# A change to a kernel

A Trainium2 kernel in Tile for eight cores. Each change is traced through the code before it is run; then its result is given, and at the end why.

## The inputs

From the reference program:

~~~python
D_MODEL = 1024
BATCH = 1
SEQ = 512
DEPTH = 2
GRID_W = 64
CTX_LEN = 256
HEAD_DIM = 64
GQA_Q_HEADS = 8
GQA_KV_HEADS = 2
GQA_GROUP = GQA_Q_HEADS // GQA_KV_HEADS
DIFF_HEADS = 4
DIFF_V_DIM = 2 * HEAD_DIM
CONV_CH = 512
CONV_WIDTH = 31
D_FF = -(-8 * D_MODEL // (3 * 256)) * 256
Q_BLOCK = 128
ROPE_THETA = 10000.0
EPS = 1e-6
ATTN_SCALE = HEAD_DIM ** -0.5
GQA_Q_W = GQA_Q_HEADS * HEAD_DIM
GQA_KV_W = GQA_KV_HEADS * HEAD_DIM
DIFF_QK_W = DIFF_HEADS * 2 * HEAD_DIM
DIFF_V_W = DIFF_HEADS * DIFF_V_DIM
CONV_IN_W = 2 * CONV_CH
IN_WIDTHS = (GQA_Q_W, GQA_KV_W, GQA_KV_W, DIFF_QK_W, DIFF_QK_W, DIFF_V_W, CONV_IN_W)
D_IN = sum(IN_WIDTHS)
IN_OFFSETS = tuple(int(v) for v in np.cumsum(IN_WIDTHS)[:-1])
N_BRANCH = 3
kernel_name = "hybrid_gqa_diffattn_conformer_prefix_dit"
~~~

The reference program's inputs, by name, type and shape, before any split over the cores:

~~~text
x: bfloat16 [1, 512, 1024]
c: bfloat16 [1, 1024]
ctx: bfloat16 [1, 256, 1024]
c_ctx: bfloat16 [1024]
w_mod: bfloat16 [2, 1024, 6144]
b_mod: bfloat16 [2, 6144]
g_norm1: bfloat16 [2, 1024]
w_in: bfloat16 [2, 1024, 3328]
w_gate: bfloat16 [2, 1024, 3072]
b_gate: bfloat16 [2, 3072]
g_q_gqa: bfloat16 [2, 64]
g_k_gqa: bfloat16 [2, 64]
g_q_diff: bfloat16 [2, 64]
g_k_diff: bfloat16 [2, 64]
lambda_q1: bfloat16 [2, 64]
lambda_k1: bfloat16 [2, 64]
lambda_q2: bfloat16 [2, 64]
lambda_k2: bfloat16 [2, 64]
g_subln: bfloat16 [2, 128]
w_dw: bfloat16 [2, 31, 512]
b_dw: bfloat16 [2, 512]
g_conv_ln: bfloat16 [2, 512]
b_conv_ln: bfloat16 [2, 512]
w_a: bfloat16 [2, 512, 1024]
w_b: bfloat16 [2, 512, 1024]
w_c: bfloat16 [2, 512, 1024]
w_out: bfloat16 [2, 1024, 1024]
g_norm2: bfloat16 [2, 1024]
w_ffn_in: bfloat16 [2, 1024, 5632]
w_ffn_out: bfloat16 [2, 2816, 1024]
~~~

## The kernel

This version passes the check below. Parts that the changes do not touch are left out, as marked.

~~~python
import math
import ml_dtypes
import numpy as np
from concourse import bass, mybir
AF = mybir.ActivationFunctionType
ALU = mybir.AluOpType
AX = mybir.AxisListType
BF = mybir.dt.bfloat16
F32 = mybir.dt.float32
I32 = mybir.dt.int32
FR = mybir.dt.float32r
G8 = [list(range(8))]
W8 = ("core_a", "core_b", "hbm")
EPS = 1e-6
D = 1024
NT = 768
CT = 256
FF = 2816
FS = 352
def input_shard_spec():
    return {
        "x": (None, None, W8),
# ... lines 23 to 35 left out
def _rope_table():
    t = np.arange(512)
    row, col = (t // 64).astype(np.float32), (t % 64).astype(np.float32)
    inv = (10000.0 ** (-np.arange(16, dtype=np.float32) / 16)).astype(np.float32)
    ang = np.stack([row[:, None] * inv, col[:, None] * inv], axis=1)
    c, s = np.cos(ang), np.sin(ang)
    cc = np.stack([c, c], axis=2).reshape(512, 64)
    ss = np.stack([-s, s], axis=2).reshape(512, 64)
    return np.concatenate([cc, ss], axis=1).astype(np.float32)
def kernel(tc, ins, outs):
    Kernel(tc, ins, outs).run()
class Kernel:
    def __init__(self, tc, ins, outs):
        self.tc, self.nc, self.ins, self.out = tc, tc.nc, ins, outs[0]
        self.cm = None
        self.recent = []
    def open_block(self, name, sems, bufs, skip=0):
        if self.cm is not None:
            self.cm.__exit__(None, None, None)
        self.r = {k: pool.tile(shape, dt, name=f"r_{name}_{k}", **kw) for k, (pool, shape, dt, kw) in bufs.items()}
        self.cm = self.tc.collective(
            replica_groups=G8, shared_outs=[t[:] for t in self.r.values()], sems=sems + skip, stream=name
        )
        self.cc = self.cm.__enter__()
        self.free = list(self.cc.sems)[skip:]
    def close_block(self):
        self.cm.__exit__(None, None, None)
        self.cm = None
    def send(self, *transfers):
        sem = self.free.pop(0)
        tot = 0
        for dst, src, pat, sizes in transfers:
            tot += self.cc.remote_dma_broadcast_einops(dst, src, remote_sem=sem, repeat=pat, sizes=sizes)
        self.cc.wait_inc(sem, tot, acquire=[t[0] for t in transfers])
    def load(self, out, in_, pace=None):
        nc = self.nc
        if pace is not None:
            if len(self.recent) >= pace:
                nc.sync.keepalive_nop([nc.sync.lower_ap(self.recent[-pace])])
            self.recent.append(out)
        nc.sync.dma_start(out=out, in_=in_)
    def fence(self, ap):
        self.nc.sync.keepalive_nop([self.nc.sync.lower_ap(ap)])
    def psA(self):
        return self.pA.tile([128, 2, 512], F32, name="psA", tag="A")
    def psS(self):
        return self.pS.tile([128, 512], F32, name="psS", tag="S")
    def psT(self):
        return self.pS.tile([128, 1024], BF, name="psT", tag="S")
    def warm(self, n):
        ps = self.psS()
        for _ in range(n):
            self.nc.tensor.matmul(ps[:], lhsT=self.idb[:], rhs=self.wsrc[:], start=True, stop=True)
    def rsqrt(self, v, n, eps):
        y = self.sb.tile([128, n], F32, name="rs_y", tag=f"rs_y{n}", bufs=3)
        x = self.sb.tile([128, n], F32, name="rs_x", tag=f"rs_x{n}", bufs=3)
        self.nc.gpsimd.tensor_scalar(out=x[:], in0=v, scalar1=eps, scalar2=None, op0=ALU.add)
        self.nc.gpsimd.tensor_tensor(out=y[:], in0=x[:], in1=self.mhalf[:, 0:n], op=ALU.pow)
        return y
    def run(self):
# ... lines 96 to 101 left out
        ):
            with tc.sbuf_pool(name="p0", bufs=1) as self.ph:
                self.setup()
                list(self.mods(0, [0, 1]))
                self.weights0()
                self.stagger(self.norm_b(0, 0, c, f"sr{c}", f"hT{c}") for c in range(3))
                self.warm(10)
                self.setup2()
                self.project(0)
                att = self.attention(0)
                next(att)
            with tc.sbuf_pool(name="p1", bufs=1, reuse_waits="tile") as self.ph:
                self.recent = []
                self.weights2(0)
                self.tab1 = self.tables(1)
                next(self.tab1)
                self.weights3(0)
                self.weights1()
                self.wmod(1, [0, 1, 2])
                list(att)
                self.ffn_phase(0)
                self.project(1)
                list(self.attention(1))
                self.ffn_phase(1)
    def open_b0(self):
        sb = self.sb
        b = {f"sr{c}": (sb, [128, 8, 2], F32, {"tag": f"sr{c}"}) for c in range(3)}
        b.update({f"hT{c}": (self.ph, [128, 8, CT], FR, {}) for c in range(3)})
        self.open_block("b0", 6, b, skip=40)
    def open_attn(self, l):
        sb = self.sb
        lat = l == 1
        chunks = (1, 2) if lat else (0, 1, 2)
        b = {}
        if not lat:
            b["csr0"] = (sb, [128, 8, 4], F32, {"tag": "csr0"})
        b["csr1"] = (sb, [128, 8, 8], F32, {"tag": "csr1"})
        for c in chunks:
            b[f"og{c}"] = (sb, [128, 4, CT], BF, {"tag": f"og{c}"})
            b[f"od{c}"] = (sb, [128, 8, 128], BF, {"tag": f"od{c}"})
            b[f"oc{c}"] = (sb, [128, 4, CT], BF, {"tag": f"oc{c}"})
        b["sh"] = (sb, [128, 8, 4], BF, {"tag": "sh"})
        self.open_block(f"at{l}", (len(chunks) * 3 + (2 if lat else 3)), b)
    def open_ffn(self, l):
        sb, ph = self.sb, self.ph
        chunks = (1, 2) if l else (0, 1, 2)
        b = {}
        for c in chunks:
            b[f"m{c}"] = (ph, [128, 8, CT], BF, {"tag": f"hT{c}_0"})
            b[f"sr{c}"] = (sb, [128, 8, 2], F32, {"tag": f"sr{c}"})
            b[f"h{c}"] = (ph, [128, 8, CT], BF, {"tag": f"hT{c}_1"})
        for c in chunks[:2]:
            b[f"f{c}"] = (ph, [128, 2, 8, CT], BF, {"tag": "hr", "bufs": 2})
            b[f"fb{c}"] = (ph, [128, 6, CT], BF, {"tag": "hrb", "bufs": 3})
        n = len(chunks) * 3 + 6
        if l:
            b["x1"] = (ph, [128, 8, 2, 128], BF, {"tag": "hT0_0"})
            b["x2"] = (ph, [128, 8, 2, 128], BF, {"tag": "hT0_1"})
            n += 2
        self.open_block(f"ff{l}", n, b)
    def open_next(self):
        sb, ph = self.sb, self.ph
        b = {f"f2{k}": (ph, [128, 8, CT], BF, {"tag": f"hT{k}_1"}) for k in range(2)}
        b["fb2"] = (ph, [128, 6, CT], BF, {"tag": "hrb", "bufs": 3})
        for c in range(3):
            b[f"sr{c}"] = (sb, [128, 8, 2], F32, {"tag": f"sr{c}"})
            b[f"hT{c}"] = (ph, [128, 8, CT], BF, {"tag": f"hT{c}_0"})
        self.open_block("nx", 9, b)
    def shift_send(self, l):
        nc, sb = self.nc, self.sb
        t = sb.tile([128, 2, 2], BF, name=f"shs{l}")
        m = self.mod[l][:, 3, :]
        nc.vector.tensor_copy(t[:, 0], m)
        nc.vector.tensor_tensor(out=t[:, 1], in0=m, in1=t[:, 0], op=ALU.subtract)
        self.sh = self.r["sh"]
        self.send((self.sh[:], t[:].rearrange("p v s -> p (v s)"), "R p f -> S p R f", None))
    def shift_bias(self, l):
# ... lines 179 to 188 left out
        fb = self.fb = self.sb.tile([128, 6, 2], F32, name=f"fb{l}")
# ... lines 190 to 193 left out
    def setup(self):
        nc, sb, ins = self.nc, self.sb, self.ins
# ... lines 196 to 202 left out
        W = self.W = [{}, {}]
        self.idb = sb.tile([128, 128], BF, name="idb")
        load(self.idb[:], idb_d[:, :])
        xin = self.ph.tile([128, 6, 128], BF, name="xin")
        load(xin[:, 0:2, :], ins["ctx"][0].rearrange("(b p) f -> p b f", p=128))
        load(xin[:, 2:6, :], ins["x"][0].rearrange("(b p) f -> p b f", p=128))
        cin = self.ph.tile([16, 128], BF, name="cin")
        load(cin[0:8, :], ins["c"][0].rearrange("(k p) -> k p", p=128))
        load(cin[8:16, :], ins["c_ctx"].rearrange("(k p) -> k p", p=128))
        vrow = self.ph.tile([16, 128], BF, name="vrow")
# ... lines 213 to 215 left out
        self.idf = sb.tile([128, 128], F32, name="idf")
        load(self.idf[:], idf_d[:, :])
        self.wmod(0, [0, 1])
        self.onesb = sb.tile([128, 1], BF, name="onesb")
        nc.vector.memset(self.onesb[:], 1.0)
        onesf = self.ph.tile([128, 192], F32, name="onesf0")
        nc.gpsimd.memset(onesf[:], 0.0)
        nc.gpsimd.memset(onesf[:, 64:192], 1.0)
        self.onesr = sb.tile([128, 128], FR, name="onesr")
        nc.vector.tensor_copy(self.onesr[:], onesf[:, 64:192])
        self.half = sb.tile([128, 2, 128], FR, name="half")
# ... lines 227 to 230 left out
        self.mhalf = sb.tile([128, 10], F32, name="mhalf")
        nc.gpsimd.memset(self.mhalf[:], -0.5)
        self.wsrc = sb.tile([128, 512], BF, name="wsrc")
        nc.vector.memset(self.wsrc[:], 0.0)
        self.mask2 = sb.tile([128, 2], F32, name="mask2")
# ... lines 236 to 238 left out
        self.xf = sb.tile([128, NT], F32, name="xf")
# ... lines 240 to 247 left out
        cth = self.ph.tile([16, 128], F32, name="cth")
        nc.scalar.activation(out=cth[:], in_=cin[:], func=AF.Tanh, scale=0.5)
        csil = self.ph.tile([16, 2, 128], BF, name="csil")
        nc.vector.scalar_tensor_tensor(out=cth[:], in0=cth[:], scalar=1.0, in1=cin[:], op0=ALU.add, op1=ALU.mult)
        nc.vector.tensor_scalar_mul(out=cth[:], in0=cth[:], scalar1=0.5)
        nc.vector.tensor_copy(csil[:, 0], cth[:])
        nc.vector.tensor_tensor(out=csil[:, 1], in0=cth[:], in1=csil[:, 0], op=ALU.subtract)
        self.cT = sb.tile([128, 8, 4], BF, name="cT")
# ... lines 256 to 264 left out
        self.vec = sb.tile([128, 90], F32, name="vec")
        nc.vector.tensor_copy(self.vec[:, 0:16], pv[:, 0:16])
        self.mod = [sb.tile([128, 6, 2], F32, name=f"mod{l}") for l in range(2)]
        self.aa = [sb.tile([128, 2, 2], F32, name=f"aa{l}") for l in range(2)]
        self.gtm = [sb.tile([128, 2, 2], F32, name=f"gtm{l}") for l in range(2)]
    def setup_loads(self):
        nc, sb, ins = self.nc, self.sb, self.ins
# ... lines 272 to 275 left out
        vrow2 = self.ph.tile([6, 128], BF, name="vrow2")
        load(vrow2[0:6, :], ins["b_gate"].rearrange("l (q n) -> (l q) n", q=3)[:, bass.ds(pid * 128, 128)])
        vrow3 = self.ph.tile([68, 2, 64], BF, name="vrow3")
# ... lines 279 to 283 left out
    def setup2(self):
        nc, sb, ins = self.nc, self.sb, self.ins
# ... lines 286 to 288 left out
        gsub = self.ph.tile([128, 2, 128], BF, name="gsub")
        load(gsub[:], ins["g_subln"][:, :].partition_broadcast(128))
        lamt = self.ph.tile([128, 4, 2, 64], BF, name="lamt")
# ... lines 292 to 295 left out
        self.idr = sb.tile([128, 128], FR, name="idr")
        nc.vector.tensor_copy(self.idr[:], self.idf[:])
        self.k0 = sb.tile([64, NT], FR, name="k0")
        self.q0 = sb.tile([64, NT], FR, name="q0")
        self.kd = sb.tile([128, NT], FR, name="kd")
        self.qd = sb.tile([128, 384], FR, name="qd")
        self.vg = sb.tile([128, 6, 64], BF, name="vg")
        self.vd = sb.tile([128, 6, 128], BF, name="vd")
        self.ul = sb.tile([128, 512 + 30], BF, name="ul")
        self.uc = sb.tile([128, 256 + 30], BF, name="uc")
        for t, n in ((self.ul, 512), (self.uc, 256)):
            nc.vector.memset(t[:, 0:15], 0.0)
            nc.vector.memset(t[:, 15 + n :], 0.0)
        self.setup3 = lambda: self._setup3(vrow2, vrow3, gsub, lamt)
    def _setup3(self, vrow2, vrow3, gsub, lamt):
        nc, sb = self.nc, self.sb
# ... lines 312 to 316 left out
        wh = sb.tile([128, 62], F32, name="wh")
        nc.vector.tensor_scalar_mul(out=wh[:], in0=self.vec[:, 28:90], scalar1=0.5)
        id2 = sb.tile([128, 64], F32, name="id2")
        nc.vector.tensor_tensor(out=id2[:], in0=self.idf[:, 0:64], in1=self.idf[:, 64:128], op=ALU.add)
        self.wh, self.id2 = wh, id2
        self.hb = sb.tile([128, 6], F32, name="hb")
        nc.vector.tensor_scalar_mul(out=self.hb[:], in0=self.vec[:, 16:22], scalar1=0.5)
        self.lnh = sb.tile([128, 4], F32, name="lnh")
        nc.vector.tensor_scalar_mul(out=self.lnh[:], in0=self.vec[:, 24:28], scalar1=0.5)
        yield
        self.wd = [self.build_wd(0)]
        yield
        self.gsubs, self.nlam = [], []
        init = [0.8 - 0.6 * math.exp(-0.3 * l) for l in range(2)]
        lp = self.ph.tile([128, 2, 2, 64], F32, name="lp")
        ld = self.ph.tile([128, 2, 2], F32, name="ld")
        for l in range(2):
            gsl = sb.tile([128, 128], F32, name=f"gsl{l}")
            nc.gpsimd.tensor_scalar(out=gsl[:], in0=gsub[:, l, :], scalar1=1.0 - init[l], scalar2=None, op0=ALU.mult)
            self.gsubs.append(gsl)
            for i in range(2):
                nc.gpsimd.tensor_tensor(out=lp[:, l, i], in0=lamt[:, 2 * i, l], in1=lamt[:, 2 * i + 1, l], op=ALU.mult)
        yield
        nc.vector.tensor_reduce(
# ... lines 341 to 343 left out
        for l in range(2):
            nl = sb.tile([128, 1], F32, name=f"nl{l}")
            nc.gpsimd.tensor_tensor(out=nl[:], in0=ld[:, l, 1:2], in1=ld[:, l, 0:1], op=ALU.subtract)
            nc.gpsimd.tensor_scalar(out=nl[:], in0=nl[:], scalar1=-init[l], scalar2=None, op0=ALU.add)
            self.nlam.append(nl)
    def wmod(self, l, qs):
        W = self.W[l].setdefault("mod", {})
        src = self.ins["w_mod"][l].rearrange("(k p) (q n) -> q p k n", p=128, q=6)
        for q in qs:
            W[q] = self.ph.tile([128, 8, 128], BF, name=f"wmod{l}_{q}", tag="wst", bufs=4 if l == 0 else 3)
            self.load(W[q][:], src[q][:, :, bass.ds(self.spid * 128, 128)], pace=3)
    def win_cols(self, l):
        win = self.ins["w_in"][l].rearrange("(k p) n -> p k n", p=128)
        p, sh, skv = self.spid, self.spid // 2, self.spid // 4
        col = lambda o, n: win[:, :, bass.ds(o, n)]
        return {
            "gq": col(p * 64, 64),
# ... lines 361 to 368 left out
    def gate_cols(self, l):
        wg = self.ins["w_gate"][l].rearrange("(k p) (q n) -> q p k n", p=128, q=3)
        return [wg[q][:, :, bass.ds(self.spid * 128, 128)] for q in range(3)]
    def weights0(self):
        nc, w, ph = self.nc, self.W[0], self.ph
        w["qkv"] = ph.tile([128, 8, 448], FR, name="wqkv0")
        w["dq"] = ph.tile([128, 8, 128], FR, name="wdq0")
        w["cv"] = ph.tile([128, 8, 128], FR, name="wcv0")
        w["g"] = ph.tile([128, 3, 8, 128], FR, name="wg0")
        c = self.win_cols(0)
        def stage(dst, *srcs):
            st = ph.tile([128, 8, 128], BF, name="wst", tag="wst", bufs=4)
            o = 0
            for s in srcs:
                n = s.shape[-1]
                self.load(st[:, :, o : o + n], s, pace=3)
                o += n
            return lambda: nc.scalar.copy(dst, st[:, :, 0:o])
        via = lambda *a: stage(*a)()
        q = w["qkv"]
        via(q[:, :, 0:128], c["gq"], c["gk"])
# ... lines 390 to 394 left out
        self.cast_cv = stage(w["cv"][:], c["ca"], c["cg"])
        self.cast_g = lambda: [stage(w["g"][:, i], s) for i, s in enumerate(self.gate_cols(0))]
    def weights1(self):
        w, ph = self.W[1], self.ph
        w["qkv"] = ph.tile([128, 8, 448], BF, name="wqkv1")
        w["dq"] = ph.tile([128, 8, 128], BF, name="wdq1")
        w["cv"] = ph.tile([128, 8, 128], BF, name="wcv1")
        w["g"] = ph.tile([128, 3, 8, 128], BF, name="wg1")
        c = self.win_cols(1)
        o = 0
        for nm in ("gq", "gk", "dk", "gv", "dv"):
            n = c[nm].shape[-1]
            self.load(w["qkv"][:, :, o : o + n], c[nm], pace=2)
            o += n
    def weights1b(self):
        w, c = self.W[1], self.win_cols(1)
        self.load(w["dq"][:], c["dq"], pace=1)
        self.load(w["cv"][:, :, 0:64], c["ca"], pace=1)
        self.load(w["cv"][:, :, 64:128], c["cg"], pace=1)
    def weights1c(self):
        w = self.W[1]
        for i, s in enumerate(self.gate_cols(1)):
            self.load(w["g"][:, i], s, pace=3)
    def weights2(self, l):
        w, ins = self.W[l], self.ins
        for nm in ("w_a", "w_b", "w_c"):
            t = w[nm] = self.ph.tile([128, 4, 128], BF, name=f"{nm}{l}", tag=nm)
            if nm == "w_b":
                self.load(t[:], ins[nm][l].rearrange("(h p) n -> p h n", p=128), pace=3)
            else:
                src = ins[nm][l].rearrange("(R a b) n -> a R b n", R=8, a=4)
                for a in range(4):
                    self.load(t[:, a, :], src[a], pace=3)
        w["out"] = self.ph.tile([128, 8, 128], BF, name=f"wout{l}", tag="wout")
        self.load(w["out"][:], ins["w_out"][l].rearrange("(k p) n -> p k n", p=128), pace=3)
    def weights3(self, l):
        w, ins = self.W[l], self.ins
        fin = ins["w_ffn_in"][l].rearrange("(k p) n -> p k n", p=128)
        w["fi"] = self.ph.tile([128, 8, 2, FS], BF, name=f"wfi{l}", tag="wfi")
        self.load(w["fi"][:, :, 0, :], fin[:, :, bass.ds(self.spid * FS, FS)], pace=3)
        self.load(w["fi"][:, :, 1, :], fin[:, :, bass.ds(self.spid * FS + FF, FS)], pace=3)
        w["fo"] = self.ph.tile([128, 8, 2, 128], BF, name=f"wfo{l}", tag="wfo")
        w["fo2"] = self.ph.tile([128, 6, 128], BF, name=f"wfo2{l}", tag="wfo2")
# ... lines 438 to 443 left out
    def tables(self, l):
        nc, sb, ph = self.nc, self.sb, self.ph
        rr = ph.tile([128, 6, 128], F32, name="rr", tag="mm", bufs=2)
        gg = ph.tile([128, 2, 4, 64], F32, name="gg", tag="mm", bufs=2)
        gb = ph.tile([128, 4, 64], BF, name="gb", tag="gb")
# ... lines 449 to 458 left out
            nc.vector.tensor_scalar_mul(out=gs[:, i], in0=gb[:, i], scalar1=0.125 if i in (0, 3) else 1.0)
        gv = gs.rearrange("p i (a h f) -> p (i a) h f", h=2, f=16)
        gw = gsw.rearrange("p i (a h f) -> p (i a) h f", h=2, f=16)
        for h in range(2):
            nc.vector.tensor_copy(gw[:, :, h, :], gv[:, :, 1 - h, :])
        CG = sb.tile([128, 2, 10, 64], F32, name=f"CG{l}", tag="CG")
        SG = sb.tile([128, 2, 10, 64], F32, name=f"SG{l}", tag="SG")
        GC = sb.tile([128, 10, 64], F32, name=f"GC{l}", tag="GC")
        self.CG, self.SG, self.GC = CG, SG, GC
        tys = (0, 1, 2, 2)
        Gv = GC[:, 0:8, :].rearrange("p (b h) d -> p b h d", b=2)
        for hd, ty in enumerate(tys):
            nc.vector.tensor_copy(Gv[:, :, hd, :], gs[:, ty, :].unsqueeze(1).to_broadcast([128, 2, 64]))
        nc.vector.tensor_copy(GC[:, 8:10, :], gs[:, 3, :].unsqueeze(1).to_broadcast([128, 2, 64]))
        yield
        for T, o, g in ((CG, 0, gs), (SG, 64, gsw)):
            for c in range(2):
                tab = rt[:, 2 * c : 2 * c + 2, o : o + 64]
                Tv = T[:, c, 0:8, :].rearrange("p (b h) d -> p b h d", b=2)
                for hd, ty in enumerate(tys):
                    nc.vector.tensor_tensor(
                        out=Tv[:, :, hd, :], in0=tab, in1=g[:, ty, :].unsqueeze(1).to_broadcast([128, 2, 64]), op=ALU.mult
                    )
                nc.vector.tensor_tensor(
                    out=T[:, c, 8:10, :],
                    in0=rtd[:, c, o : o + 64].unsqueeze(1).to_broadcast([128, 2, 64]),
                    in1=g[:, 3, :].unsqueeze(1).to_broadcast([128, 2, 64]),
                    op=ALU.mult,
                )
                yield
    def build_wd(self, l):
        wd = self.sb.tile([128, 31, 64], BF, name=f"wd{l}", tag="wd")
        self.nc.vector.tensor_tensor(
            out=wd[:],
            in0=self.id2[:].unsqueeze(1).to_broadcast([128, 31, 64]),
            in1=self.wh[:, l * 31 : (l + 1) * 31].unsqueeze(2).to_broadcast([128, 31, 64]),
            op=ALU.mult,
        )
        return wd
    def mods(self, l, qs):
        nc = self.nc
        q0, n = qs[0], len(qs)
        pm = self.psS()
        for i, q in enumerate(qs):
            for k in range(8):
                nc.tensor.matmul(
                    pm[:, 4 * i : 4 * i + 4], lhsT=self.W[l]["mod"][q][:, k, :], rhs=self.cT[:, k, :], start=(k == 0), stop=(k == 7)
                )
        yield
        m = self.mod[l]
        mv = m[:, q0 : q0 + n, :]
        pv = pm[:, 0 : 4 * n].rearrange("p (q v s) -> p q v s", v=2, s=2)
        nc.vector.tensor_tensor(
            out=mv, in0=pv[:, :, 0, :], in1=self.vec[:, l * 6 + q0 : l * 6 + q0 + n].unsqueeze(2).to_broadcast([128, n, 2]), op=ALU.add
        )
        nc.vector.tensor_tensor(out=mv, in0=pv[:, :, 1, :], in1=mv, op=ALU.add)
        if 1 in qs:
            self.scale_col(l, 0)
        if 4 in qs:
            self.scale_col(l, 1)
        for i, q in ((0, 2), (1, 5)):
            if q in qs:
                nc.vector.tensor_scalar_mul(out=self.gtm[l][:, i, :], in0=m[:, q, :], scalar1=0.5)
        yield
    def scale_col(self, l, i):
        nc = self.nc
        nc.vector.tensor_scalar(
            out=self.aa[l][:, i, :],
            in0=self.mod[l][:, 1 + 3 * i, :],
            scalar1=1.0,
            scalar2=self.vec[:, 12 + 2 * i + l : 13 + 2 * i + l],
            op0=ALU.add,
            op1=ALU.mult,
        )
    def norm_a(self, i, c, key):
        nc, sb = self.nc, self.sb
        xs = self.xf[:, c * CT : (c + 1) * CT]
        sq = sb.tile([128, CT], BF, name="sq", tag="sq", bufs=2)
        nc.scalar.activation(out=sq[:], in_=xs, func=AF.Square, scale=1.0 / 32)
        ps = self.psS()
        for b in range(2):
            nc.tensor.matmul(ps[:, b : b + 1], lhsT=sq[:, b * 128 : (b + 1) * 128], rhs=self.onesb[:], start=True, stop=True)
        st = sb.tile([128, 2], F32, name="st", tag="st", bufs=3)
        nc.vector.tensor_copy(st[:], ps[:, 0:2])
        self.send((self.r[key][:], st[:], "R p f -> S p R f", None))
    def norm_b(self, l, i, c, key, dst):
        nc, sb = self.nc, self.sb
        s = 1 if c == 0 else 0
        xs = self.xf[:, c * CT : (c + 1) * CT]
        ss = sb.tile([128, 2], F32, name="ss", tag="ss", bufs=3)
        nc.vector.tensor_reduce(out=ss[:], in_=self.r[key][:].rearrange("p r b -> p b r"), axis=AX.X, op=ALU.add)
        rs = self.rsqrt(ss[:], 2, EPS)
        yield
        dg = sb.tile([128, 2, 128], FR, name="dg", tag="dg", bufs=2)
        for b in range(2):
            nc.vector.tensor_scalar(out=dg[:, b], in0=self.idf[:], scalar1=rs[:, b : b + 1], scalar2=None, op0=ALU.mult)
        pb = self.psS()
        nc.tensor.matmul(pb[:, 0:CT], lhsT=self.onesr[:], rhs=dg[:].rearrange("p b t -> p (b t)"), start=True, stop=True)
        yield
        hf = sb.tile([128, CT], F32, name="hf", tag="hf")
        nc.vector.scalar_tensor_tensor(
            out=hf[:], in0=xs, scalar=self.aa[l][:, i, s : s + 1], in1=pb[:, 0:CT], op0=ALU.mult, op1=ALU.mult
        )
        wide = l == 0 and i == 0
        ho = sb.tile([128, CT], FR if wide else BF, name="ho", tag="ho", bufs=3)
        nc.vector.tensor_scalar(out=ho[:], in0=hf[:], scalar1=self.mod[l][:, 3 * i, s : s + 1], scalar2=None, op0=ALU.add)
        self.send((self.r[dst][:], ho[:], "R p f -> S p R f", None))
        yield
    def stagger(self, gens, warm=0):
        gens = list(gens)
        n = len(gens)
        for t in range(n + 2):
            if warm:
                self.warm(warm)
            for i in range(n - 1, -1, -1):
                if 0 <= t - i < 3:
                    next(gens[i])
    def qkv_mm(self, l, c, hT, queries):
        nc, sb, ph, w = self.nc, self.sb, self.ph, self.W[l]
        ps = self.psA()
        for b in range(2):
            lt = lambda k: hT[:, k, b * 128 : (b + 1) * 128]
            for k in range(8):
                nc.tensor.matmul(
# ... lines 583 to 589 left out
        if queries:
            n = 10
            if l == 0:
                hq = ph.tile([128, 8, 128], FR, name="hq", tag="hq")
# ... lines 594 to 603 left out
    def qkv_post(self, l, c, ps, n):
        nc, sb, ph = self.nc, self.sb, self.ph
        pf = ps[:].rearrange("p a b -> p (a b)")
        pq = pf[:, 0 : n * 64]
        d3 = lambda a: a.rearrange("p (n d) -> p n d", d=64)
        sc = ph.tile([128, 3, 640], F32, name="sc", tag="hr", bufs=2)
        nc.scalar.activation(out=sc[:, 0, 0 : n * 64], in_=pq, func=AF.Square, scale=0.125)
# ... lines 611 to 613 left out
        ss = sb.tile([128, n], F32, name="qss", tag=f"qss{n}", bufs=2)
# ... lines 615 to 617 left out
        xn = sc[:, 0, 0 : n * 64]
        nc.vector.tensor_tensor(out=d3(xn), in0=d3(pq), in1=rs[:].unsqueeze(2).to_broadcast([128, n, 64]), op=ALU.mult)
        mm = ph.tile([128, 2, 640], FR, name="mm", tag="mm", bufs=2)
        m1, t2 = mm[:, 0], mm[:, 1]
        tab = self.GC[:] if c == 0 else self.CG[:, c - 1]
        nc.vector.tensor_tensor(out=d3(m1[:, 0 : n * 64]), in0=d3(xn), in1=tab[:, 0:n, :], op=ALU.mult)
        parts = [m1]
        if c:
            v = lambda a: a.rearrange("p (g h f) -> p g h f", h=2, f=16)
            sg = self.SG[:, c - 1].rearrange("p n d -> p (n d)")
            for h in range(2):
                nc.vector.tensor_tensor(
                    out=v(t2[:, 0 : n * 64])[:, :, h, :],
                    in0=v(xn)[:, :, 1 - h, :],
                    in1=v(sg[:, 0 : n * 64])[:, :, h, :],
                    op=ALU.mult,
                )
            parts.append(t2)
        yield parts
    def qkv_tr(self, l, c, parts, queries):
# ... lines 638 to 652 left out
    def conv_in(self, l, c, hT):
        nc, sb, w = self.nc, self.sb, self.W[l]
        ps = self.psS()
        for k in range(8):
            nc.tensor.matmul(ps[:, 0:CT], lhsT=w["cv"][:, k, :], rhs=hT[:, k, :], start=(k == 0), stop=(k == 7))
        tg = sb.tile([64, CT], F32, name="cvt", tag="cvt")
# ... lines 659 to 661 left out
        for h in range(2):
            nc.vector.scalar_tensor_tensor(
                out=u[64 * h : 64 * h + 64, o : o + CT], in0=tg[:], scalar=1.0, in1=ps[0:64, 0:CT], op0=ALU.add, op1=ALU.mult
            )
    def conv_unit(self, l, lat):
        nc, sb = self.nc, self.sb
        u = self.ul if lat else self.uc
        hs = 256 if lat else 128
        nb = hs // 128
        wd = self.wd[l]
        ps = [self.psS(), self.psS()]
        for tt in range(16):
            for r in range(2):
# ... lines 675 to 677 left out
                for h in range(2):
                    nc.tensor.matmul(
                        ps[r][64 * h : 64 * h + 64, 0:hs],
                        lhsT=wd[64 * r : 64 * r + 64, t, :],
                        rhs=u[64 * r : 64 * r + 64, h * hs + t : h * hs + t + hs],
                        start=(tt == 0),
# ... lines 684 to 686 left out
        y = sb.tile([128, 2, hs], F32, name="cy", tag=f"cy{int(lat)}")
# ... lines 688 to 697 left out
        st = sb.tile([128, 2 * n], F32, name="cst", tag="cst", bufs=2)
# ... lines 699 to 704 left out
        ss = sb.tile([128, 2, n], F32, name="css", tag="css", bufs=2)
# ... lines 706 to 708 left out
        var = sb.tile([128, n], F32, name="cvar", tag="cvar", bufs=2)
        nc.gpsimd.tensor_tensor(out=var[:], in0=ss[:, 0], in1=ss[:, 0], op=ALU.mult)
        nc.gpsimd.tensor_tensor(out=var[:], in0=ss[:, 1], in1=var[:], op=ALU.subtract)
        nc.gpsimd.tensor_scalar(out=var[:], in0=var[:], scalar1=0.0, scalar2=None, op0=ALU.max)
        rs = self.rsqrt(var[:], n, EPS)
        rm = sb.tile([128, n], F32, name="crm", tag="crm", bufs=2)
        nc.gpsimd.tensor_tensor(out=rm[:], in0=ss[:, 0], in1=rs[:], op=ALU.mult)
        yield 1
        yield 1
        pb = self.psS()[:].rearrange("p (v t) -> p v t", v=2)
        for v, sc in enumerate((rs, rm)):
            if v:
                yield 1
            dg = sb.tile([128, 4, 128], FR, name="cdg", tag="cdg")
            for j in range(n):
                nc.vector.tensor_scalar(out=dg[:, (j % 2) * nb + j // 2], in0=self.idf[:], scalar1=sc[:, j : j + 1], scalar2=None, op0=ALU.mult)
            for h in range(2):
                nc.tensor.matmul(
# ... lines 727 to 733 left out
        z = sb.tile([128, hs], F32, name="cz", tag="cz")
        gl, bl = self.lnh[:, l : l + 1], self.lnh[:, 2 + l : 3 + l]
        nc.vector.scalar_tensor_tensor(out=z[:], in0=y[:, 0], scalar=gl, in1=pb[:, 0, 0:hs], op0=ALU.mult, op1=ALU.mult)
        nc.vector.scalar_tensor_tensor(out=z[:], in0=pb[:, 1, 0:hs], scalar=gl, in1=z[:], op0=ALU.mult, op1=ALU.subtract)
        th = sb.tile([128, hs], F32, name="cth2", tag="cth2")
        nc.scalar.activation(out=th[:], in_=z[:], func=AF.Tanh, scale=-1.0, bias=bl)
        nc.scalar.activation(out=z[:], in_=z[:], func=AF.Identity, scale=-1.0, bias=bl)
        yield 1
        o = sb.tile([128, hs], BF, name="co", tag="co", bufs=2)
        nc.vector.scalar_tensor_tensor(out=o[:], in0=th[:], scalar=1.0, in1=z[:], op0=ALU.add, op1=ALU.mult)
        pat = "R (a b) f -> S (R b) a f"
        if lat:
# ... lines 746 to 750 left out
    def score(self, q, k, nkey):
        nc, sb = self.nc, self.sb
        ps = self.psA()
        pf = ps[:].rearrange("p a b -> p (a b)")
        for s0 in range(0, nkey, 512):
            s1 = min(nkey, s0 + 512)
            nc.tensor.matmul(pf[:, s0:s1], lhsT=q, rhs=k[:, s0:s1], start=True, stop=True)
        return pf[:, 0:nkey]
    def rowmax(self, pf):
        mx = self.sb.tile([128, 1], F32, name="mx", tag="mx", bufs=4)
        self.nc.vector.reduce_max(mx[:], pf, axis=AX.X, negate=True)
        return mx
    def expo(self, pf, mx, p):
        sm = self.sb.tile([128, 1], F32, name="sm", tag="sm", bufs=4)
        self.nc.scalar.activation(out=p, in_=pf, func=AF.Exp, bias=mx[:], accum_out=sm[:])
        return sm
    def recip(self, sm):
        r = self.sb.tile([128, 1], F32, name="rc", tag="rc", bufs=4)
        self.nc.vector.reciprocal(r[:], sm[:])
        return r
    def flip(self, p, nk):
        pt = self.psT()
        for t in range(nk):
            self.nc.tensor.transpose(pt[:, t * 128 : (t + 1) * 128], p[:, t * 128 : (t + 1) * 128], self.idb[:])
        return pt
    def unflip(self, pt, nk):
        h = nk // 2
        a = self.sb.tile([128, 3, 128], BF, name="pTa", tag="pTa", bufs=2)
        b = self.sb.tile([128, 3, 128], BF, name="pTb", tag="pTb", bufs=2)
        v = pt[:].rearrange("p (n t) -> p n t", t=128)
        self.nc.vector.tensor_copy(a[:, 0:h], v[:, 0:h])
        self.nc.scalar.copy(b[:, 0:h], v[:, h : 2 * h])
        return [a[:, t] for t in range(h)] + [b[:, t] for t in range(h)]
    def gqa_unit(self, l, c, b):
        nc, sb = self.nc, self.sb
# ... lines 786 to 792 left out
        p = sb.tile([128, NT], BF, name="pe", tag="pe", bufs=3)
        sm = self.expo(pf, mx, p[:, 0:n])
        yield
        r = self.recip(sm)
        nc.vector.tensor_scalar(out=p[:, 0:n], in0=p[:, 0:n], scalar1=r[:], scalar2=None, op0=ALU.mult)
        yield
        pt = self.flip(p, nk)
# ... lines 800 to 808 left out
        if b == 1:
            ogs = sb.tile([64, CT], BF, name="ogs", tag="ogs", bufs=2)
# ... lines 811 to 813 left out
    def diff_unit(self, l, c, m):
        nc, sb = self.nc, self.sb
# ... lines 816 to 822 left out
        if m == 0:
            self.pp[c] = self.ph.tile([128, 2, NT], F32, name="pp", tag="hr", bufs=2)
# ... lines 825 to 828 left out
        if m == 0:
            nc.scalar.activation(out=pp[:, 0, 0:n], in_=pp[:, 0, 0:n], func=AF.Copy, scale=r[:])
            while True:
                yield
        nc.vector.tensor_tensor(out=r[:], in0=r[:], in1=self.nlam[l][:], op=ALU.mult)
        p = sb.tile([128, NT], BF, name="pe", tag="pe", bufs=3)
        nc.vector.scalar_tensor_tensor(
            out=p[:, 0:n], in0=pp[:, 1, 0:n], scalar=r[:], in1=pp[:, 0, 0:n], op0=ALU.mult, op1=ALU.add
        )
        yield
# ... lines 839 to 845 left out
        sq = sb.tile([128, 128], F32, name="dsq", tag="dsq", bufs=2)
        ss = sb.tile([128, 1], F32, name="dss", tag="dss", bufs=2)
# ... lines 848 to 850 left out
        db = sb.tile([128, 128], BF, name="db", tag="db", bufs=2)
        nc.vector.scalar_tensor_tensor(out=db[:], in0=po[:, 0:128], scalar=rs[:], in1=self.gsubs[l][:], op0=ALU.mult, op1=ALU.mult)
        pt = self.psT()
        nc.tensor.transpose(pt[:, 0:128], db[:], self.idb[:])
        ods = sb.tile([128, 128], BF, name="ods", tag="ods", bufs=2)
# ... lines 856 to 858 left out
    def attention(self, l):
        chunks = (1, 2) if l else (0, 1, 2)
        self.pp = {}
        units = []
        for c in chunks:
            units += [self.diff_unit(l, c, 0), self.diff_unit(l, c, 1), self.gqa_unit(l, c, 0), self.gqa_unit(l, c, 1)]
        fill = list(self.fillers)
        conv = {}
        if not l:
            conv[3] = self.conv_unit(l, False)
        if l:
            active = [self.cv]
        else:
            active = [self.conv_unit(l, True)]
            next(active[0])
        step = lambda i: next(units[i]) if 0 <= i < len(units) else None
        pend = iter(())
        mods = [] if l else [(1, [0, 1, 2])]
        step(0)
        self.ro = self.r
        self.mg = {}
        early = {15: 0, 16: 1} if l == 0 else {12: 1}
        for j in range(len(units) + 5):
# ... lines 882 to 889 left out
            if j in conv:
                active.append(conv[j])
                next(conv[j])
            for cv in active:
                next(cv, 0)
            if j in early:
                if j + 1 == len(units) + 5:
                    for cv in active:
                        for _ in cv:
                            pass
                self.merge(l, early[j])
            for _ in range(2 if not l else 1):
                if fill:
                    fill.pop(0)()
            if l == 0 and j == 3:
                assert not fill
                yield
            next(pend, None)
            if j == (11 if l == 0 else 8):
                self.shift_bias(l)
            if mods and j >= 12:
                pend = self.mods(*mods.pop(0))
                next(pend)
        for cv in active:
            for _ in cv:
                pass
        for f in fill:
            f()
        next(pend, None)
        for m in mods:
            list(self.mods(*m))
    def gate(self, l, c, q, hT):
        nc, w = self.nc, self.W[l]
        if q == 0:
            self.tg[c] = self.sb.tile([128, 3, CT], F32, name=f"tg{c}", tag=f"tg{c}")
        ps = self.psS()
        for k in range(8):
            nc.tensor.matmul(ps[:, 0:CT], lhsT=w["g"][:, q, k, :], rhs=hT[:, k, :], start=(k == 0), stop=(k == 7))
        nc.scalar.activation(
            out=self.tg[c][:, q, :], in_=ps[:, 0:CT], func=AF.Tanh, scale=0.5, bias=self.hb[:, l * 3 + q : l * 3 + q + 1]
        )
    def merge(self, l, c):
        nc, sb, w, tg = self.nc, self.sb, self.W[l], self.tg[c]
# ... lines 933 to 937 left out
        for q, (nm, src) in enumerate(srcs):
# ... lines 939 to 941 left out
            nc.vector.scalar_tensor_tensor(
                out=tg[:, q], in0=tg[:, q, :], scalar=1.0, in1=ps[:, 0:CT], op0=ALU.add, op1=ALU.mult
            )
        nc.vector.tensor_tensor(out=tg[:, 0], in0=tg[:, 0], in1=tg[:, 1], op=ALU.add)
        mg = self.mg[c] = sb.tile([128, CT], BF, name="mg", tag="mg", bufs=2)
        nc.vector.tensor_tensor(out=mg[:], in0=tg[:, 0], in1=tg[:, 2], op=ALU.add)
    def merge_send(self, c):
        self.send((self.r[f"m{c}"][:], self.mg[c][:], "R p f -> S p R f", None))
    def out_proj(self, l, c):
        nc, w = self.nc, self.W[l]
        mr = self.r[f"m{c}"]
        ps = self.psS()
        for k in range(8):
            nc.tensor.matmul(ps[:, 0:CT], lhsT=w["out"][:, k, :], rhs=mr[:, k, :], start=(k == 0), stop=(k == 7))
        return ps
    def residual(self, l, i, c, ps):
        nc = self.nc
        s = 1 if c == 0 else 0
        xs = self.xf[:, c * CT : (c + 1) * CT]
        nc.vector.scalar_tensor_tensor(
            out=xs, in0=ps[:, 0:CT], scalar=self.gtm[l][:, i, s : s + 1], in1=xs, op0=ALU.mult, op1=ALU.add
        )
    def scaled(self, l, c):
        nc, sb = self.nc, self.sb
        s = 1 if c == 0 else 0
        ho = sb.tile([128, CT], BF, name="ho", tag="ho", bufs=3)
        nc.vector.tensor_scalar(
            out=ho[:], in0=self.xf[:, c * CT : (c + 1) * CT], scalar1=self.aa[l][:, 1, s : s + 1], scalar2=None, op0=ALU.mult
        )
        self.send((self.r[f"h{c}"][:], ho[:], "R p f -> S p R f", None))
    def spread(self, c, sr):
        nc, sb = self.nc, self.sb
        ss = sb.tile([128, 2], F32, name="ss", tag="ss", bufs=3)
        nc.vector.tensor_reduce(out=ss[:], in_=sr[:].rearrange("p r b -> p b r"), axis=AX.X, op=ALU.add)
        rs = self.rsqrt(ss[:], 2, EPS)
        yield
        dg = sb.tile([128, 2, 128], FR, name="dg", tag="dg", bufs=2)
        for b in range(2):
            nc.vector.tensor_scalar(out=dg[:, b], in0=self.idf[:], scalar1=rs[:, b : b + 1], scalar2=None, op0=ALU.mult)
        yield
        pb = self.psS()
        nc.tensor.matmul(pb[:, 0:CT], lhsT=self.onesr[:], rhs=dg[:].rearrange("p b t -> p (b t)"), start=True, stop=True)
        rb = self.rb[c] = sb.tile([128, CT], F32, name=f"rb{c}", tag=("GC", "hf", "cz")[c])
        nc.scalar.copy(rb[:], pb[:, 0:CT])
        yield
    def ffn_in(self, l, c, hT, hook):
        nc, sb, w = self.nc, self.sb, self.W[l]
        s = 1 if c == 0 else 0
        hid = sb.tile([128, 3, CT], BF, name="hid", tag="hid", bufs=2)
        for j in range(3):
            n = 128 if j < 2 else 96
            ps = self.psS()[:].rearrange("p (g t) -> p g t", g=2)
            for g in range(2):
                for k in range(8):
                    nc.tensor.matmul(
                        ps[0:n, g, :], lhsT=w["fi"][:, k, g, j * 128 : j * 128 + n], rhs=hT[:, k, :], start=(k == 0), stop=(k == 7)
                    )
            next(hook, None)
            ft = sb.tile([128, 2, CT], F32, name="ft", tag="CG" if self.nft % 2 else "SG")
            self.nft += 1
            nc.vector.tensor_tensor(
                out=ft[0:n], in0=ps[0:n], in1=self.rb[c][0:n].unsqueeze(1).to_broadcast([n, 2, CT]), op=ALU.mult
            )
            nc.scalar.activation(out=ft[0:n, 0], in_=ft[0:n, 0], func=AF.Identity, bias=self.fb[0:n, 2 * j, s : s + 1])
            th = self.ph.tile([128, CT], F32, name="fth", tag="fth", bufs=2)
            nc.scalar.activation(out=th[0:n], in_=ft[0:n, 0], func=AF.Tanh, scale=0.5)
            self.flush()
            self.pend.append((l, c, j, n, s, ft, th, hid))
        return hid
    def flush(self):
        nc = self.nc
        while self.pend:
            l, c, j, n, s, ft, th, hid = self.pend.pop(0)
            t = self.ph.tile([128, CT], F32, name="fs", tag="fs")
            nc.vector.scalar_tensor_tensor(out=t[0:n], in0=th[0:n], scalar=1.0, in1=ft[0:n, 0], op0=ALU.add, op1=ALU.mult)
            nc.vector.scalar_tensor_tensor(
                out=hid[0:n, j], in0=ft[0:n, 1], scalar=self.fb[0:n, 2 * j + 1, s : s + 1], in1=t[0:n], op0=ALU.add, op1=ALU.mult
            )
            if j < 2:
                self.send((self.fpart(c, j), hid[:, j, :], "R p f -> S p R f", None))
            else:
                self.send((self.r[f"fb{c}"][:], hid[0:96, 2, :], "R (a b) f -> S (R b) a f", {"a": 6}))
    def fpart(self, c, k):
        return self.r["f20" if k == 0 else "f21"][:] if "f20" in self.r else self.r[f"f{c}"][:, k]
    def ffn_out(self, l, c, hr, hr2):
        return list(self.ffn_out_steps(l, c, hr, hr2))[-1]
    def ffn_out_steps(self, l, c, hr, hr2):
        nc, w = self.nc, self.W[l]
        ps = self.psS()
        n = 0
        for k in range(2):
            for r in range(8):
                nc.tensor.matmul(ps[:, 0:CT], lhsT=w["fo"][:, r, k, :], rhs=hr[k][:, r, :], start=(n == 0), stop=False)
                n += 1
        yield
        for a in range(6):
            nc.tensor.matmul(ps[:, 0:CT], lhsT=w["fo2"][:, a, :], rhs=hr2[:, a, :], start=False, stop=(a == 5))
        yield ps
    def finish(self, c):
        nc, sb = self.nc, self.sb
        xb = sb.tile([128, CT], BF, name="xb", tag="sq", bufs=2)
        nc.scalar.copy(xb[:], self.xf[:, c * CT : (c + 1) * CT])
        pt = self.psT()
        for b in range(2):
            nc.tensor.transpose(pt[:, b * 128 : (b + 1) * 128], xb[:, b * 128 : (b + 1) * 128], self.idb[:])
        xo = sb.tile([128, 2, 128], BF, name="xo", tag="mg", bufs=2)
        nc.vector.tensor_copy(xo[:].rearrange("p b f -> p (b f)"), pt[:, 0:CT])
        xr = self.r[f"x{c}"]
        self.send((xr[:], xo[:], "R p b f -> S p R b f", None))
        self.xr = getattr(self, "xr", {})
        self.xr[c] = xr
    def store(self, c):
        nc = self.nc
        for b in range(2):
            t0 = (c - 1) * CT + b * 128
            xo = self.ph.tile([128, 8, 128], BF, name="xrow", tag="wst", bufs=3)
            nc.vector.tensor_copy(xo[:], self.xr[c][:, :, b, :])
            nc.sync.dma_start(out=self.out[0, t0 : t0 + 128, :], in_=xo[:].rearrange("p r f -> p (r f)"))
    def project(self, l):
        hT = {c: self.r[f"hT{c}"] for c in range(3)}
        self.tg = {}
        q = lambda c: not (l == 1 and c == 0)
        first = l == 0
        post, parts = {}, {}
        def mm(c):
            post[c] = self.qkv_post(l, c, *self.qkv_mm(l, c, hT[c], q(c)))
        def post_a(c):
            next(post[c])
        def post_b(c):
            parts[c] = next(post[c])
        tr = lambda c: self.qkv_tr(l, c, parts[c], q(c))
        cin = lambda c: self.conv_in(l, c, hT[c])
        gate = lambda c, i: self.gate(l, c, i, hT[c])
        gl = [(c, i) for c in ((0, 1, 2) if first else (1, 2)) for i in range(3)]
        def g():
            gate(*gl.pop(0))
        mm(0)
        if first:
            list(self.tab0)
            post_a(0)
            s3 = self.setup3()
            mm(1)
# ... lines 1084 to 1088 left out
            cin(0)
            self.warm(6)
            mm(2)
            for f in casts:
# ... lines 1093 to 1102 left out
            cin(1)
            cin(2)
            self.open_attn(l)
            self.warm(4)
            tr(2)
            list(s3)
            list(self.mods(0, [2, 3, 4, 5]))
            self.shift_send(0)
        else:
            post_a(0)
            mm(1)
            post_b(0)
            post_a(1)
            mm(2)
            tr(0)
            post_b(1)
            post_a(2)
            self.fence(hT[2][:])
            self.weights1c()
            self.wmod(1, [3, 4, 5])
            self.weights2(1)
            self.weights3(1)
            cin(1)
            cin(2)
            tr(1)
            post_b(2)
            self.cv = self.conv_unit(1, True)
            next(self.cv)
            next(self.cv)
            self.open_attn(l)
            g()
            tr(2)
        self.fillers = [lambda c=c, i=i: gate(c, i) for c, i in gl]
        if not first:
            self.fillers[2:2] = [lambda: list(self.mods(1, [3, 4, 5])), lambda: self.shift_send(1)]
    def ffn_phase(self, l):
        chunks = (1, 2) if l else (0, 1, 2)
        self.open_ffn(l)
        for c in chunks:
            if c not in self.mg:
                self.merge(l, c)
            self.merge_send(c)
        ps = {}
        prev = None
        def close(c):
            self.residual(l, 0, c, ps[c])
            self.scaled(l, c)
            self.norm_a(1, c, f"sr{c}")
        for c in chunks:
            self.warm(8 if prev is None else 2)
            ps[c] = self.out_proj(l, c)
            if prev is not None:
                close(prev)
            prev = c
        close(prev)
        if l == 0:
            self.fence(self.r["h2"][:])
            self.weights1b()
        hid, f = {}, {}
        self.rb = {}
        self.pend, self.nft = [], 0
        sp = [self.spread(c, self.r[f"sr{c}"]) for c in chunks]
        next(sp[0])
        next(sp[0])
        def steps():
            for i, g in enumerate(sp):
                next(g)
                if i + 1 < len(sp):
                    next(sp[i + 1])
                    next(sp[i + 1])
                yield
        hook = steps()
        hn = {c: self.r[f"h{c}"] for c in chunks}
        for c in chunks:
            hid[c] = self.ffn_in(l, c, hn[c], hook)
            if c:
                self.flush()
            f[c] = [self.fpart(c, k) for k in range(2)], self.r[f"fb{c}"]
            if c == 1 and l == 0:
                self.open_next()
        if l == 0:
            self.fence(self.r["fb2"][:])
            ps[0] = self.ffn_out(l, 0, *f[0])
            self.residual(l, 1, 0, ps[0])
            ps[1] = self.ffn_out(l, 1, *f[1])
            self.norm_a(0, 0, "sr0")
            self.residual(l, 1, 1, ps[1])
            last = self.ffn_out_steps(l, 2, *f[2])
            next(last)
            self.norm_a(0, 1, "sr1")
            nb = [self.norm_b(1, 0, c, f"sr{c}", f"hT{c}") for c in range(3)]
            next(nb[0])
            ps[2] = next(last)
            next(nb[0])
            self.residual(l, 1, 2, ps[2])
            next(nb[1])
            next(nb[0])
            self.norm_a(0, 2, "sr2")
            next(nb[1])
            next(nb[1])
            self.warm(4)
            next(nb[2])
            self.warm(4)
            next(nb[2])
            next(nb[2])
            self.wd.append(self.build_wd(1))
            list(self.tab1)
        else:
            for c in chunks:
                ps[c] = self.ffn_out(l, c, *f[c])
                self.residual(l, 1, c, ps[c])
                self.finish(c)
                if c == 1:
                    self.warm(4)
            for c in chunks:
                self.store(c)
            self.close_block()
~~~

## The check

Each version is built for the chip and then run in the instruction-level simulator with its race detector on. The run must end, and the outputs must be finite and agree with the reference within bounds. A version can fail by a data race, a semaphore race, a deadlock, NaN or inf, wrong values, a read of memory that it has not written, or a refusal by the build. The simulator fills memory that was never written with NaN and refuses most reads of bytes that still belong to an earlier tile. Tile gives a tile its slot at its first write; tiles of one tag take their slots in the order in which the code first writes them, while other ready work may be reordered; a deadlock over slots is found when the kernel is built.

## Change 1, to the kernel above

~~~diff
--- before.py
+++ after.py
@@ -486,6 +486,18 @@
                     op=ALU.mult,
                 )
                 yield
+    def side_work(self):
+        wd = self.sb.tile([128, 31, 64], BF, name="wd1", tag="wd")
+        self.wd.append(wd)
+        for a, b in ((0, 11), (11, 21), (21, 31)):
+            self.nc.vector.tensor_tensor(
+                out=wd[:, a:b],
+                in0=self.id2[:].unsqueeze(1).to_broadcast([128, b - a, 64]),
+                in1=self.wh[:, 31 + a : 31 + b].unsqueeze(2).to_broadcast([128, b - a, 64]),
+                op=ALU.mult,
+            )
+            yield
+        yield from self.tab1
     def build_wd(self, l):
         wd = self.sb.tile([128, 31, 64], BF, name=f"wd{l}", tag="wd")
         self.nc.vector.tensor_tensor(
@@ -981,7 +993,7 @@
         yield
         pb = self.psS()
         nc.tensor.matmul(pb[:, 0:CT], lhsT=self.onesr[:], rhs=dg[:].rearrange("p b t -> p (b t)"), start=True, stop=True)
-        rb = self.rb[c] = sb.tile([128, CT], F32, name=f"rb{c}", tag=("GC", "hf", "cz")[c])
+        rb = self.rb[c] = sb.tile([128, CT], F32, name=f"rb{c}", tag="pe", bufs=3)
         nc.scalar.copy(rb[:], pb[:, 0:CT])
         yield
     def ffn_in(self, l, c, hT, hook):
@@ -997,8 +1009,7 @@
                         ps[0:n, g, :], lhsT=w["fi"][:, k, g, j * 128 : j * 128 + n], rhs=hT[:, k, :], start=(k == 0), stop=(k == 7)
                     )
             next(hook, None)
-            ft = sb.tile([128, 2, CT], F32, name="ft", tag="CG" if self.nft % 2 else "SG")
-            self.nft += 1
+            ft = self.ph.tile([128, 2, CT], F32, name="ft", tag="wst", bufs=3)
             nc.vector.tensor_tensor(
                 out=ft[0:n], in0=ps[0:n], in1=self.rb[c][0:n].unsqueeze(1).to_broadcast([n, 2, CT]), op=ALU.mult
             )
@@ -1007,6 +1018,8 @@
             nc.scalar.activation(out=th[0:n], in_=ft[0:n, 0], func=AF.Tanh, scale=0.5)
             self.flush()
             self.pend.append((l, c, j, n, s, ft, th, hid))
+            if c < 2:
+                next(self.side, None)
         return hid
     def flush(self):
         nc = self.nc
@@ -1033,7 +1046,7 @@
             for r in range(8):
                 nc.tensor.matmul(ps[:, 0:CT], lhsT=w["fo"][:, r, k, :], rhs=hr[k][:, r, :], start=(n == 0), stop=False)
                 n += 1
-        yield
+            yield
         for a in range(6):
             nc.tensor.matmul(ps[:, 0:CT], lhsT=w["fo2"][:, a, :], rhs=hr2[:, a, :], start=False, stop=(a == 5))
         yield ps
@@ -1041,6 +1054,7 @@
         nc, sb = self.nc, self.sb
         xb = sb.tile([128, CT], BF, name="xb", tag="sq", bufs=2)
         nc.scalar.copy(xb[:], self.xf[:, c * CT : (c + 1) * CT])
+        yield
         pt = self.psT()
         for b in range(2):
             nc.tensor.transpose(pt[:, b * 128 : (b + 1) * 128], xb[:, b * 128 : (b + 1) * 128], self.idb[:])
@@ -1050,6 +1064,7 @@
         self.send((xr[:], xo[:], "R p b f -> S p R b f", None))
         self.xr = getattr(self, "xr", {})
         self.xr[c] = xr
+        yield
     def store(self, c):
         nc = self.nc
         for b in range(2):
@@ -1130,11 +1145,11 @@
             next(self.cv)
             next(self.cv)
             self.open_attn(l)
+            list(self.mods(1, [3, 4, 5]))
+            self.shift_send(1)
             g()
             tr(2)
         self.fillers = [lambda c=c, i=i: gate(c, i) for c, i in gl]
-        if not first:
-            self.fillers[2:2] = [lambda: list(self.mods(1, [3, 4, 5])), lambda: self.shift_send(1)]
     def ffn_phase(self, l):
         chunks = (1, 2) if l else (0, 1, 2)
         self.open_ffn(l)
@@ -1160,10 +1175,13 @@
             self.weights1b()
         hid, f = {}, {}
         self.rb = {}
-        self.pend, self.nft = [], 0
+        self.pend = []
         sp = [self.spread(c, self.r[f"sr{c}"]) for c in chunks]
+        self.side = iter(()) if l else self.side_work()
         next(sp[0])
+        next(self.side, None)
         next(sp[0])
+        next(self.side, None)
         def steps():
             for i, g in enumerate(sp):
                 next(g)
@@ -1180,6 +1198,8 @@
             f[c] = [self.fpart(c, k) for k in range(2)], self.r[f"fb{c}"]
             if c == 1 and l == 0:
                 self.open_next()
+        for _ in self.side:
+            pass
         if l == 0:
             self.fence(self.r["fb2"][:])
             ps[0] = self.ffn_out(l, 0, *f[0])
@@ -1188,6 +1208,7 @@
             self.norm_a(0, 0, "sr0")
             self.residual(l, 1, 1, ps[1])
             last = self.ffn_out_steps(l, 2, *f[2])
+            next(last)
             next(last)
             self.norm_a(0, 1, "sr1")
             nb = [self.norm_b(1, 0, c, f"sr{c}", f"hT{c}") for c in range(3)]
@@ -1205,15 +1226,19 @@
             self.warm(4)
             next(nb[2])
             next(nb[2])
-            self.wd.append(self.build_wd(1))
-            list(self.tab1)
         else:
-            for c in chunks:
-                ps[c] = self.ffn_out(l, c, *f[c])
-                self.residual(l, 1, c, ps[c])
-                self.finish(c)
-                if c == 1:
-                    self.warm(4)
+            ps[1] = self.ffn_out(l, 1, *f[1])
+            self.residual(l, 1, 1, ps[1])
+            fin = {c: self.finish(c) for c in chunks}
+            next(fin[1])
+            last = self.ffn_out_steps(l, 2, *f[2])
+            next(last)
+            next(fin[1])
+            next(last)
+            ps[2] = next(last)
+            self.residual(l, 1, 2, ps[2])
+            next(fin[2])
+            next(fin[2])
             for c in chunks:
                 self.store(c)
             self.close_block()
~~~

### Trace

1. The diff, hunk by hunk:
 - `side_work` builds `wd1` (tag "wd") in slices 0:11, 11:21, 21:31, then runs `self.tab1`.
 - `rb` moves from tags GC/hf/cz to "pe", bufs 3.
 - `ft` moves from sb tags CG/SG to ph tag "wst", bufs 3; `nft` goes.
 - `ffn_in` steps `self.side` when c < 2.
 - `ffn_out_steps` yields inside the k loop.
 - `finish` becomes a generator with two yields.
 - `mods(1,[3,4,5])` and `shift_send(1)` move from the fillers into `project(1)`.
 - `ffn_phase` creates, steps and drains `side`, adds a `next(last)`, drops the old tail, and reorders the layer 1 ending.

2. `wd1`. The slice widths are 11+10+10 = 31, and `wh[:, 31+a : 31+b]` covers columns 31 to 61, as `l * 31` did for l=1. Inputs `id2` and `wh` are SBUF tiles starting at partition 0, so the two-input VectorE operands share a quadrant. Could `wd0` still be wanted? Its readers are the conv units of `attention(0)`, and that method ends with `for cv in active: for _ in cv: pass`, run by `list(att)` before `ffn_phase(0)`. `self.wd` holds one entry then, so the append gives index 1, used by `conv_unit(1, True)` in `project(1)`. All 31 taps are written by the third step, and the drain loop guarantees that step.

3. `tab1`. It was started by `next(self.tab1)` in `run`. The printed yield after GC cannot be the first one: in the passing code `rb0` took tag "GC" before the tables were read, and GC, still to be read, would have held the slot. So an earlier yield lies in the hidden lines 449-458. Resuming now writes GC, CG and SG during the FFN. Who else writes those tags then? Formerly `rb0` and `ft`; both have moved in this diff. The layer 0 tables were last read by `qkv_post` in `project(0)`. Sources `rr` and `gg` sit in ph tag "mm", whose other user, `qkv_post`, next runs in `project(1)`. `for _ in self.side: pass` finishes the tables before `project(1)` reads them.

4. `rb` in "pe". `pe` is [128,768] BF = 1536 bytes; `rb` is [128,256] F32 = 1024 bytes, so the slot does not grow. Layer 0 writes rb0, rb1, rb2 into three slots, whose earlier tenants were read in `attention(0)`. First trip: `next(hook)` at c=0, j=0 runs the third part of sp[0], writing rb0 before `ft` reads it; j=1 gives rb1, j=2 rb2. No fourth tenant appears until `attention(1)`, after the last reads. Layer 1 needs two slots only. No hold-and-wait arises.

5. `ft` in "wst". [128,2,256] F32 is 2048 bytes and [128,8,128] BF is 2048 bytes: an exact fit, with bufs 3 matching `wmod` for l=1 and `xrow`. Slot history in p1: wmod1_0..2, read by `mods(1,[0,1,2])` inside `attention(0)`; then nine `ft` tiles. At trip j, ft(j) is written, `flush` reads ft(j-1), and ft(j) is queued, so at most two are live and three slots suffice. The last one, (2,2), is flushed by `if c: self.flush()`. Then wmod1_3..5 take the slots in `project(1)`, then six `ft` of layer 1, then four `xrow`. Would layer 1's `ft` need the slot of an unread wmod tile? `mods(1,[3,4,5])` now runs in `project(1)`, well before `ffn_phase(1)`. Row 96 and up of the third `ft` is neither written nor read, since every access is `0:n`.

6. Moved `mods`. `self.wmod(1, [3, 4, 5])` is called earlier in the same branch, so W[1]["mod"][3..5] exist. Could the TensorE stream wait for loads that wait for it? The loads sit behind `fence(hT[2])`, `weights1c` (own tiles) and `pace` nops on earlier loads; their slots wait for layer 0 `ft` readers. None of those depends on the later `g()` or `tr(2)`. The `weights2` and `weights3` loads queue behind them. The extra PSUM use is one "S" tile, released by the VectorE adds in the same `list`. At that point `self.cv` may hold two S tiles; formerly the same `mods` ran as a filler with that conv unit active, so the peak is alike. The number of pS buffers is in hidden lines of `run`.

7. Moved `shift_send(1)`. It follows `open_attn(l)`, so `self.r["sh"]` is the at1 buffer. The block asks for 2*3+2 = 8 semaphores; by the buffer list there are six og/od/oc sends, csr1 and sh, eight in all. The pop order changes identically on all cores, since every core runs the same trace. Does the `sh` buffer still serve layer 0? Its reader is `shift_bias(0)` at j=11 in `attention(0)`. `mod[1][:,3]` is written by `mods` immediately before. Any handshake of `tc.collective` is unchanged, and the send stays inside the open block. `shift_bias(1)` at j=8 still comes after.

8. Fillers. `gl` has six entries, `g()` takes one, five remain; `attention(1)` makes 8+5 = 13 trips, one filler each, so the gates of chunk 1 are done long before `merge` at j=12. Nothing indexes the removed fillers.

9. `ffn_out_steps` now yields after k=0, after k=1, then `ps`. `ffn_out` takes the last element: `ps`. Layer 0 calls `next(last)` twice, then `ps[2] = next(last)`: third yield, correct. Layer 1 likewise: next, next, `ps[2] = next(last)`. The start flag is `n == 0` and n reaches 16 across yields; the stop is on a == 5. Interleaved matmuls go to other S tiles, and two live PSUM tiles never share a bank, so no other `start` clears this group's bits.

10. `finish`. First `next` copies xf chunk 1 to `xb`; second does the transposes, `xo`, send and `self.xr[c] = xr`, stopping at the final yield. Both chunks get two nexts before `store`. `residual(1,1,1)` precedes the first copy, and `residual(1,1,2)` precedes fin[2]. The x1, x2 sends keep their order; layer 1 sends total 2+2+2+6+2 = 14 against n = 14. Two S tiles live at once (`last` and the `psT`) also occurred in layer 0 with `norm_a`.

11. Leftovers. `self.side` is set before `ffn_in` first uses it, and is empty for layer 1. The dropped `warm(4)` only wrote scratch PSUM. `hf` and `cz` keep their ordinary users.

12. Weighing: no printed line yields a fault. The riskiest new access is `ft` in "wst", sharing slots with the DMA-written `wmod` tiles; it closes on `list(self.mods(1, [3, 4, 5]))` standing in `project(1)` ahead of `ffn_phase(1)`, and on `flush` for the reverse hand-over. The remaining doubt is the hidden head of `tables` and the earlier collective send. The forecast is a pass.

Verdict before the run: it passes the check (chance of passing: 86 in 100).

### Result

The version passed the check.

## Why change 1 passed

A near version deadlocked:

~~~text
concourse.bass_interp.DeadlockException: Deadlock detected!
Tile GC1_1868 (needed by I-1869, InstTensorCopy from kernel.py::471) is waiting for a slot of tag 'GC' of pool 'sb' (bufs=1); all of that tag's slots are held by rb0_1803.
Tile psS_2025 (needed by I-2026, InstMatmult from kernel.py::1008) is waiting for a slot of tag 'S' of pool 'pS' (bufs=4); all of that tag's slots are held by psS_1874, psS_1911, psS_1943, psS_1975.
If the tiles on a line above must be live at the same time, raise bufs= for their tag or give some of them another tag.
[cut]
~~~

From that version to this one:

~~~diff
--- before.py
+++ after.py
@@ -994,5 +994,5 @@
         pb = self.psS()
         nc.tensor.matmul(pb[:, 0:CT], lhsT=self.onesr[:], rhs=dg[:].rearrange("p b t -> p (b t)"), start=True, stop=True)
-        rb = self.rb[c] = sb.tile([128, CT], F32, name=f"rb{c}", tag=("GC", "hf", "cz")[c])
+        rb = self.rb[c] = sb.tile([128, CT], F32, name=f"rb{c}", tag="pe", bufs=3)
         nc.scalar.copy(rb[:], pb[:, 0:CT])
         yield
~~~

The riskiest point is the moved table work. `next(self.side, None)` at the end of each trip of `ffn_in` with `c < 2` steps the side work. Chunk 0's first trip writes the last slice of `wd1`; from its second trip on the step resumes `self.tab1`, which first writes `GC` in tag "GC", while `rb0` is still needed by the third trip of chunk 0. The line that keeps it right is `tag="pe", bufs=3`: `rb0`, `rb1` and `rb2` take one of its three slots each, and the earlier users of "pe" in the attention units have been read before `ffn_phase(0)`.

The near version differs only in that line. There `rb0` sat in "GC" (bufs=1). The message says GC1_1868, needed by I-1869, waits for the slot held by rb0_1803. Chunk 0 has three `ft` multiplies that read `self.rb[c]` on VectorE. The GC copy was coded before the last of them, so `rb0` could not be released before a write that itself waited for its release.

The "S" line is likely the knock-on: four `psS` tiles wait for VectorE readers behind I-1869. The rule comes from the message and Tile's slot order: tiles of one tag are first written in code order, and a held slot must free first. In the kernel before the change, `list(self.tab1)` at the end of the layer 0 branch protected the same tag.

On a chip. No chip run of this version is shown, and a pass in the simulator leaves that open.

The trace in hindsight. The forecast was right. Step 3 decided it, with step 4: step 3 names `rb0` and `ft` as the former holders of "GC", "CG" and "SG" and notes that both moved; step 4 counts three `rb` tiles for three slots. The recounts hold: 8 semaphores in `at1`, 14 in `ff1`, 13 attention trips, nine and six `ft` tiles.

Step 3 inferred a yield hidden in `tables` before GC; the near message, with GC1 asked for after rb0_1803, confirms that order. Step 12 named `ft` in "wst" as riskiest, while the near run shows the `rb` tag to be the tight spot. The pass settles its doubts about the hidden head of `tables` and the earlier send in the simulator. Steps 6 and 7 leaned on left-out lines.

To carry over. When work that first-writes a bufs=1 tag is moved earlier, list every other tile of that tag and check that its last reader stands before the new write in code order; if not, and that reader is held behind the write, give one of the tiles another tag with free slots, raise `bufs=` for the tag, or keep the write behind the reader.
